# Moving the per-sequence loads of the selected value pages from the sync queue to the GpSimd queue in the decode attention stage

A Trainium2 kernel in raw Bass, reviewed for correctness before it was run.

## The reference

~~~python
import math
import jax, jax.numpy as jnp
from jax import lax
import numpy as np
D_MODEL = 1024
BATCH = 1
SEQ = 1024
DEPTH = 1
DEC_BATCH = 8
DEC_SEQ = 1
PAST_LEN = 2048
PAGE_SIZE = 128
HEAD_DIM = 64
N_HEADS = D_MODEL // HEAD_DIM
NSA_HEADS = N_HEADS // 2
RET_HEADS = N_HEADS - NSA_HEADS
KV_GROUPS = 2
HPG = NSA_HEADS // KV_GROUPS
CMP_BLK = 32
CMP_STRIDE = 16
CMP_HID = 4 * HEAD_DIM
SEL_BLK = 64
SEL_TOPN = 16
WINDOW = 512
Q_BLK = 128
RET_CHUNK = 128
D_FF = ((8 * D_MODEL + 3 * 256 - 1) // (3 * 256)) * 256
NSA_W = NSA_HEADS * HEAD_DIM
KV_W = KV_GROUPS * HEAD_DIM
GATE_W = NSA_HEADS * 3
RET_W = RET_HEADS * HEAD_DIM
IN_COLS = NSA_W + 6 * KV_W + GATE_W + 4 * RET_W
SPLITS = [NSA_W, NSA_W + 6 * KV_W, NSA_W + 6 * KV_W + GATE_W,
          NSA_W + 6 * KV_W + GATE_W + RET_W, NSA_W + 6 * KV_W + GATE_W + 2 * RET_W,
          NSA_W + 6 * KV_W + GATE_W + 3 * RET_W]
ROPE_THETA = 10000.0
RMS_EPS = 1e-6
kernel_name = 'hybrid_nsa_retention_decode_step'
def rmsnorm(x, g):
    xf = x.astype(jnp.float32)
    y = xf * lax.rsqrt(jnp.mean(xf * xf, axis=-1, keepdims=True) + RMS_EPS)
    return (y * g.astype(jnp.float32)).astype(x.dtype)
def rope(x, pos):
    half = HEAD_DIM // 2
    inv = 1.0 / (ROPE_THETA ** (jnp.arange(half, dtype=jnp.float32) / half))
    ang = pos.astype(jnp.float32)[:, None] * inv[None, :]
    cos = jnp.cos(ang)[:, None, :]
    sin = jnp.sin(ang)[:, None, :]
    xf = x.astype(jnp.float32)
    x1, x2 = xf[..., :half], xf[..., half:]
    return jnp.concatenate([x1 * cos - x2 * sin, x2 * cos + x1 * sin], axis=-1).astype(x.dtype)
def masked_softmax(s, mask):
    s = jnp.where(mask, s, -jnp.inf)
    m = jnp.max(s, axis=-1, keepdims=True)
    m = jnp.where(jnp.isfinite(m), m, 0.0)
    e = jnp.where(mask, jnp.exp(s - m), 0.0)
    return e / jnp.maximum(jnp.sum(e, axis=-1, keepdims=True), 1e-30)
def project(h, w_in, pos):
    B, T, _ = h.shape
    p = h @ w_in
    q, kv, gt, rq, rk, rv, rg = jnp.split(p, SPLITS, axis=-1)
    q = rope(q.reshape(B, T, NSA_HEADS, HEAD_DIM), pos)
    kv = kv.reshape(B, T, 3, 2, KV_GROUPS, HEAD_DIM)
    k = rope(kv[:, :, :, 0].reshape(B, T, 3 * KV_GROUPS, HEAD_DIM), pos).reshape(B, T, 3, KV_GROUPS, HEAD_DIM)
    v = kv[:, :, :, 1]
    rows = jnp.stack([k[:, :, 0], v[:, :, 0], k[:, :, 1], v[:, :, 1]], axis=2)
    win = jnp.stack([k[:, :, 2], v[:, :, 2]], axis=2)
    gates = jax.nn.sigmoid(gt.reshape(B, T, NSA_HEADS, 3))
    hs = (B, T, RET_HEADS, HEAD_DIM)
    rq = rope(rq.reshape(hs), pos)
    rk = rope(rk.reshape(hs), pos) * (HEAD_DIM ** -0.5)
    return q, gates, rows, win, rq, rk, rv.reshape(hs), rg.reshape(hs)
def compress(rows, pos_emb, w1, w2):
    L = rows.shape[0]
    nb = (L - CMP_BLK) // CMP_STRIDE + 1
    idx = np.arange(nb)[:, None] * CMP_STRIDE + np.arange(CMP_BLK)[None, :]
    blk = rows[idx] + pos_emb[None, :, None, :]
    blk = blk.transpose(0, 2, 1, 3).reshape(nb, KV_GROUPS, CMP_BLK * HEAD_DIM)
    return jax.nn.gelu(blk @ w1) @ w2
def block_cover(L):
    nb = (L - CMP_BLK) // CMP_STRIDE + 1
    nsel = -(-L // SEL_BLK)
    c0 = np.arange(nb) * CMP_STRIDE
    s0 = np.arange(nsel) * SEL_BLK
    m = (c0[None, :] < s0[:, None] + SEL_BLK) & (c0[None, :] + CMP_BLK > s0[:, None])
    return jnp.asarray(m.astype(np.float32))
def nsa_queries(q, gates, q_pos, kcb, vcb, cover, ks, vs, kw, vw, w_pos):
    Sq = q.shape[0]
    L = ks.shape[0]
    scale = HEAD_DIM ** -0.5
    qg = q.reshape(Sq, KV_GROUPS, HPG, HEAD_DIM)
    nb = kcb.shape[0]
    blk_end = jnp.asarray(np.arange(nb) * CMP_STRIDE + CMP_BLK - 1, jnp.int32)
    s_c = jnp.einsum('sghd,ngd->sghn', qg, kcb).astype(jnp.float32) * scale
    p_c = masked_softmax(s_c, (blk_end[None, :] <= q_pos[:, None])[:, None, None, :])
    o_c = jnp.einsum('sghn,ngd->sghd', p_c.astype(vcb.dtype), vcb)
    imp = jnp.einsum('sghn,jn->sgj', p_c, cover)
    nsel = cover.shape[0]
    j = jnp.arange(nsel)[None, :]
    cur = (q_pos // SEL_BLK)[:, None]
    forced = (j == 0) | (j == cur) | (j == cur - 1)
    valid = j * SEL_BLK <= q_pos[:, None]
    score = jnp.where(forced[:, None], jnp.inf, jnp.where(valid[:, None], imp, -jnp.inf))
    n_top = min(SEL_TOPN, nsel)
    _, idx = lax.top_k(score, n_top)
    tok = (idx[..., None] * SEL_BLK + jnp.arange(SEL_BLK)).reshape(Sq, KV_GROUPS, n_top * SEL_BLK)
    tok_c = jnp.minimum(tok, L - 1)
    g_idx = jnp.arange(KV_GROUPS)[None, :, None]
    k_g = ks[tok_c, g_idx]
    v_g = vs[tok_c, g_idx]
    s_s = jnp.einsum('sghd,sgkd->sghk', qg, k_g).astype(jnp.float32) * scale
    p_s = masked_softmax(s_s, (tok <= q_pos[:, None, None])[:, :, None, :])
    o_s = jnp.einsum('sghk,sgkd->sghd', p_s.astype(v_g.dtype), v_g)
    wmask = (w_pos[None, :] <= q_pos[:, None]) & (w_pos[None, :] > q_pos[:, None] - WINDOW) & (w_pos[None, :] >= 0)
    s_w = jnp.einsum('sghd,wgd->sghw', qg, kw).astype(jnp.float32) * scale
    p_w = masked_softmax(s_w, wmask[:, None, None, :])
    o_w = jnp.einsum('sghw,wgd->sghd', p_w.astype(vw.dtype), vw)
    g = gates.reshape(Sq, KV_GROUPS, HPG, 3).astype(o_c.dtype)
    o = g[..., 0:1] * o_c + g[..., 1:2] * o_s + g[..., 2:3] * o_w
    return o.reshape(Sq, NSA_W)
def nsa_prompt_seq(q, gt, rows, win, cw):
    pk, w1k, w2k, pv, w1v, w2v = cw
    L = q.shape[0]
    kcb = compress(rows[:, 0], pk, w1k, w2k)
    vcb = compress(rows[:, 1], pv, w1v, w2v)
    cover = block_cover(L)
    win_pad = jnp.concatenate([jnp.zeros((WINDOW,) + win.shape[1:], win.dtype), win], axis=0)
    def qblock(i):
        start = i * Q_BLK
        qb = lax.dynamic_slice_in_dim(q, start, Q_BLK, 0)
        gb = lax.dynamic_slice_in_dim(gt, start, Q_BLK, 0)
        wb = lax.dynamic_slice_in_dim(win_pad, start, WINDOW + Q_BLK, 0)
        q_pos = start + jnp.arange(Q_BLK)
        w_pos = start - WINDOW + jnp.arange(WINDOW + Q_BLK)
        return nsa_queries(qb, gb, q_pos, kcb, vcb, cover, rows[:, 2], rows[:, 3], wb[:, 0], wb[:, 1], w_pos)
    return lax.map(qblock, jnp.arange(L // Q_BLK)).reshape(L, NSA_W)
def nsa_sample_seq(q, gt, rows, win_cat, pages, pool, q_pos, w_pos, cw):
    pk, w1k, w2k, pv, w1v, w2v = cw
    past = pool[pages]
    past = past.reshape((-1,) + past.shape[2:])
    full = jnp.concatenate([past, rows], axis=0)
    kcb = compress(full[:, 0], pk, w1k, w2k)
    vcb = compress(full[:, 1], pv, w1v, w2v)
    cover = block_cover(full.shape[0])
    return nsa_queries(q, gt, q_pos, kcb, vcb, cover, full[:, 2], full[:, 3], win_cat[:, 0], win_cat[:, 1], w_pos)
def log_gamma():
    return jnp.log(1.0 - 2.0 ** (-5.0 - jnp.arange(RET_HEADS, dtype=jnp.float32)))
def retention_chunk(state, q, k, v, lg):
    C = q.shape[1]
    i = jnp.arange(C, dtype=jnp.float32)
    diff = i[:, None] - i[None, :]
    causal = diff >= 0
    decay = jnp.where(causal[None], jnp.exp(jnp.where(causal, diff, 0.0)[None] * lg[:, None, None]), 0.0)
    att = jnp.einsum('bihd,bjhd->bhij', q, k) * decay[None]
    o = jnp.einsum('bhij,bjhe->bihe', att, v)
    o = o + jnp.einsum('bihd,bhde->bihe', q, state) * jnp.exp((i + 1.0)[:, None] * lg[None, :])[None, :, :, None]
    k_dec = k * jnp.exp((C - 1.0 - i)[:, None] * lg[None, :])[None, :, :, None]
    state = state * jnp.exp(C * lg)[None, :, None, None] + jnp.einsum('bjhd,bjhe->bhde', k_dec, v)
    return state, o
def retention_prompt(q, k, v, lg):
    B, T, H, d = q.shape
    n = T // RET_CHUNK
    def to_chunks(a):
        return a.reshape(B, n, RET_CHUNK, H, d).transpose(1, 0, 2, 3, 4)
    s0 = jnp.zeros((B, H, d, d), jnp.float32)
    state, o = lax.scan(lambda s, c: retention_chunk(s, c[0], c[1], c[2], lg), s0,
                        (to_chunks(q), to_chunks(k), to_chunks(v)))
    return state, o.transpose(1, 0, 2, 3, 4).reshape(B, T, H, d)
def retention_out(o, g, dtype):
    o = o * lax.rsqrt(jnp.mean(o * o, axis=-1, keepdims=True) + RMS_EPS)
    o = o * jax.nn.silu(g.astype(jnp.float32))
    B, T = o.shape[:2]
    return o.reshape(B, T, RET_W).astype(dtype)
def swiglu(h, wg, wu, wd):
    return (jax.nn.silu(h @ wg) * (h @ wu)) @ wd
def setup_inputs(seed: int = 0) -> dict:
    key = jax.random.key(seed)
    ks = jax.random.split(key, 24)
    n_pages = PAST_LEN // PAGE_SIZE
    n_pool = (DEC_BATCH * n_pages * 5) // 4
    wbuf = min(WINDOW, PAST_LEN)
    f32 = jnp.float32
    def nrm(k, shape, s=1.0):
        return jax.random.normal(k, shape, f32) * s
    page_table = jax.random.permutation(ks[5], n_pool)[: DEC_BATCH * n_pages].reshape(DEC_BATCH, n_pages).astype(jnp.int32)
    return {
        'x_prompt': nrm(ks[0], (BATCH, SEQ, D_MODEL)),
        'x_sample': nrm(ks[1], (DEC_BATCH, DEC_SEQ, D_MODEL)),
        'cache_kv': nrm(ks[2], (DEPTH, n_pool, PAGE_SIZE, 4, KV_GROUPS, HEAD_DIM)),
        'cache_win': nrm(ks[3], (DEPTH, DEC_BATCH, wbuf, 2, KV_GROUPS, HEAD_DIM)),
        'state_ret': nrm(ks[4], (DEPTH, DEC_BATCH, RET_HEADS, HEAD_DIM, HEAD_DIM)),
        'page_table': page_table,
        'ln1': 1.0 + nrm(ks[6], (DEPTH, D_MODEL), 0.02),
        'w_in': nrm(ks[7], (DEPTH, D_MODEL, IN_COLS), D_MODEL ** -0.5),
        'cmp_pos_k': nrm(ks[8], (DEPTH, CMP_BLK, HEAD_DIM), 0.1),
        'cmp_w1_k': nrm(ks[9], (DEPTH, CMP_BLK * HEAD_DIM, CMP_HID), (CMP_BLK * HEAD_DIM) ** -0.5),
        'cmp_w2_k': nrm(ks[10], (DEPTH, CMP_HID, HEAD_DIM), CMP_HID ** -0.5),
        'cmp_pos_v': nrm(ks[11], (DEPTH, CMP_BLK, HEAD_DIM), 0.1),
        'cmp_w1_v': nrm(ks[12], (DEPTH, CMP_BLK * HEAD_DIM, CMP_HID), (CMP_BLK * HEAD_DIM) ** -0.5),
        'cmp_w2_v': nrm(ks[13], (DEPTH, CMP_HID, HEAD_DIM), CMP_HID ** -0.5),
        'w_out': nrm(ks[14], (DEPTH, D_MODEL, D_MODEL), D_MODEL ** -0.5),
        'ln2': 1.0 + nrm(ks[15], (DEPTH, D_MODEL), 0.02),
        'w_gate': nrm(ks[16], (DEPTH, D_MODEL, D_FF), D_MODEL ** -0.5),
        'w_up': nrm(ks[17], (DEPTH, D_MODEL, D_FF), D_MODEL ** -0.5),
        'w_down': nrm(ks[18], (DEPTH, D_FF, D_MODEL), D_FF ** -0.5),
        'ln_f': 1.0 + nrm(ks[19], (D_MODEL,), 0.02),
    }
def reference(x_prompt, x_sample, cache_kv, cache_win, state_ret, page_table, ln1, w_in,
              cmp_pos_k, cmp_w1_k, cmp_w2_k, cmp_pos_v, cmp_w1_v, cmp_w2_v, w_out, ln2,
              w_gate, w_up, w_down, ln_f):
    f32 = jnp.float32
    lg = log_gamma()
    past_len = page_table.shape[1] * PAGE_SIZE
    s_p = x_prompt.shape[1]
    s_s = x_sample.shape[1]
    pos_p = jnp.arange(s_p)
    pos_s = past_len + jnp.arange(s_s)
    win_keep = min(WINDOW, s_p)
    wbuf = cache_win.shape[2]
    w_pos_s = past_len - wbuf + jnp.arange(wbuf + s_s)
    xp, xs = x_prompt, x_sample
    kv_p, kv_s, win_p, win_s, ret_p, ret_s = [], [], [], [], [], []
    for l in range(DEPTH):
        cw = (cmp_pos_k[l], cmp_w1_k[l], cmp_w2_k[l], cmp_pos_v[l], cmp_w1_v[l], cmp_w2_v[l])
        hp = rmsnorm(xp, ln1[l])
        q, gt, rows, win, rq, rk, rv, rg = project(hp, w_in[l], pos_p)
        o_nsa = lax.map(lambda a: nsa_prompt_seq(a[0], a[1], a[2], a[3], cw), (q, gt, rows, win))
        st, o_r = retention_prompt(rq.astype(f32), rk.astype(f32), rv.astype(f32), lg)
        mix = jnp.concatenate([o_nsa, retention_out(o_r, rg, xp.dtype)], axis=-1) @ w_out[l]
        xp = xp + mix
        xp = xp + swiglu(rmsnorm(xp, ln2[l]), w_gate[l], w_up[l], w_down[l])
        kv_p.append(rows)
        win_p.append(win[:, s_p - win_keep:])
        ret_p.append(st.astype(x_prompt.dtype))
        hs = rmsnorm(xs, ln1[l])
        q, gt, rows, win, rq, rk, rv, rg = project(hs, w_in[l], pos_s)
        pool = cache_kv[l]
        win_cat = jnp.concatenate([cache_win[l], win], axis=1)
        o_nsa = lax.map(lambda a: nsa_sample_seq(a[0], a[1], a[2], a[3], a[4], pool, pos_s, w_pos_s, cw),
                        (q, gt, rows, win_cat, page_table))
        st, o_r = retention_chunk(state_ret[l].astype(f32), rq.astype(f32), rk.astype(f32), rv.astype(f32), lg)
        mix = jnp.concatenate([o_nsa, retention_out(o_r, rg, xs.dtype)], axis=-1) @ w_out[l]
        xs = xs + mix
        xs = xs + swiglu(rmsnorm(xs, ln2[l]), w_gate[l], w_up[l], w_down[l])
        kv_s.append(rows)
        win_s.append(win_cat[:, s_s:])
        ret_s.append(st.astype(state_ret.dtype))
    y_prompt = rmsnorm(xp, ln_f)
    y_sample = rmsnorm(xs, ln_f)
    return (y_prompt, y_sample, jnp.stack(kv_p), jnp.stack(kv_s), jnp.stack(win_p), jnp.stack(win_s),
            jnp.stack(ret_p), jnp.stack(ret_s))
_drawn_inputs = setup_inputs
def setup_inputs(seed=0):
    import zlib
    import numpy as np
    out = dict(_drawn_inputs(seed))
    spreads = {}
    factors = {'cmp_pos_k': 24.172, 'cmp_pos_v': 2.735, 'ln2': 4.082, 'ln_f': 8.03}
    for name, (base, spread) in spreads.items():
        noise = np.random.default_rng([zlib.crc32(name.encode()), seed]).standard_normal(out[name].shape)
        drawn = base * np.exp(spread * noise) if base else spread * noise
        out[name] = __import__('jax').numpy.asarray(drawn.astype(out[name].dtype))
    for name, factor in factors.items():
        out[name] = (out[name] * factor).astype(out[name].dtype)
    return out
~~~

## The kernel before

This version passed the check below.

Parts that the change does not touch are left out, as marked.

~~~python
from contextlib import ExitStack
import concourse.bass as bass
import numpy as np
from concourse import mybir
F32 = mybir.dt.float32
F32R = mybir.dt.float32r
BF16 = mybir.dt.bfloat16
I32 = mybir.dt.int32
ALU = mybir.AluOpType
ACT = mybir.ActivationFunctionType
AX = mybir.AxisListType
P = 128
DM = 1024
KT = DM // P
SEQ = 1024
NB_SEQ = 8
PAST = 2048
PAGE = 128
NPOOL = 160
HD = 64
NT = 9
TP = SEQ // P
TOK = SEQ + NB_SEQ
FF = 2816
NF = FF // P
TC = TOK // 3
WIN = 512
EPS = 1e-6
CH = 16
HCH = CH // 2
NEG = -1e30
NSEL = 33
NRANK = 30
TOP = 13
QW, KVW, GW, RW = 512, 768, 24, 512
KV0 = QW
R0 = QW + KVW + GW
CHUNKS = [("ret", i) for i in range(4)] + ["kv", "win", "q"]
NCH = len(CHUNKS)
WIDTH = [512] * 5 + [256 + GW, 512]
NI = NCH * NT
NRAW = 5
NSLOT = 6
FP = 8
PARTS = [(0, 8), (8, 7), (15, 7)]
CORE = P + DM + 256 + 8 * TOK + NSLOT * DM
KEPT = 8 * SEQ + 64 + NT * GW + 8 + 24 + 192
WORDS = CORE + 2 * 8 * TOK + 2 * FP * TOK + 4 * DM
CONST = {}
# ... lines 50 to 77 left out
NCONST = constants().shape[1]
N_EARLY = CONST["causal"][0] - P
N_LATE = CONST["kdec"][0]
class Named:
    pass
class Semaphores:
    def __init__(self, nc, ctx):
        self.nc, self.ctx, self.by_name, self.own_counts = nc, ctx, {}, {}
    def __getitem__(self, name):
        if name not in self.by_name:
            self.by_name[name] = self.ctx.enter_context(self.nc.semaphore(name))
# ... lines 89 to 109 left out
def place_core(nc, ctx):
    core = ctx.enter_context(nc.sbuf_tensor("core", [P, CORE], F32))
    m = Named()
    m.banks = ctx.enter_context(nc.psum_tensor("banks", [P, 8, 512], F32))
# ... lines 114 to 136 left out
def place_hidden(nc, ctx, m):
    halves = ctx.enter_context(nc.sbuf_tensor("hidden", [P, 16 * TOK + 16 * 512], F32R))
# ... lines 139 to 145 left out
def place_retention(nc, ctx, m):
    n = N_EARLY + 8 * 512 + 4 * 512 + 3840 - 2048
    a = Room(ctx.enter_context(nc.sbuf_tensor("retention", [P, n], F32, side="right")), 0)
# ... lines 149 to 156 left out
def place_kept(nc, ctx, m):
    room = Room(ctx.enter_context(nc.sbuf_tensor("kept", [P, KEPT], F32,
# ... lines 159 to 168 left out
def place_keys(nc, ctx, m):
    n = CONST["rope"][1]
    a = Room(ctx.enter_context(nc.sbuf_tensor("keys", [P, n + 4 * 512], F32, side="right")), 0)
# ... lines 172 to 174 left out
def place_mixer(nc, ctx, m):
    arena = ctx.enter_context(nc.sbuf_tensor("arena", [P, WORDS - CORE - KEPT], F32))
# ... lines 177 to 184 left out
    sel = b(4096)
    m.selk, m.selv = (sel[:, 2048 * i:2048 * i + 2048].rearrange("p (h t n) -> p h t n", h=2, t=HCH) for i in range(2))
    w1k = b(4096)
    m.w1 = [w.rearrange("p (k n) -> p k n", k=16) for w in (w1k, w1v)]
# ... lines 189 to 193 left out
    m.cbias = b(4)
    m.pages = b(NB_SEQ * PAST // PAGE).bitcast(I32)
    x = Room(m.pool, 0)
    m.cmpb = x(4096).rearrange("p (h t n) -> p h t n", h=2, t=HCH)
# ... lines 198 to 205 left out
    x = Room(m.lnb, 0)
    m.kcb, m.vcb = [x(128), x(128)], [x(128), x(128)]
    m.PT = x(168)
    m.bst, m.imp, m.blkm, m.pcn = x(40), x(32), x(32), x(128)
# ... lines 210 to 220 left out
def place_feed_forward(nc, ctx, m):
    halves = ctx.enter_context(nc.sbuf_tensor("halves", [P, WORDS - CORE], F32R))
# ... lines 223 to 276 left out
TURN_STEPS = (3, 6)
def stage_project(nc, s, m, io, first, end):
# ... lines 279 to 289 left out
    with nc.Block() as block:
        @block.sync
        def _(sp):
# ... lines 293 to 322 left out
            for n in range(n0, n1):
# ... lines 324 to 337 left out
                if kind == "kv":
                    dst = io.kvp[t * P:(t + 1) * P, :] if t < TP else io.kvs
                    sp.dma_start(dst, slot[0:rows(t), :]).then_inc(out, 16)
                elif kind == "win":
# ... lines 342 to 584 left out
                            last_mm.then_inc(s["w_used"], 1)
                    last_mm.then_inc(s["proj_done"], 1)
                k = n - 1
                if here(k) and turns(k):
                    kind, t = CHUNKS[k // NT], k % NT
                    r = rows(t)
                    pe.wait_ge(s["roped"], k + 1)
                    wait(pe, "tkept", turns_before(k))
                    if n + 1 < NT:
                        pe.wait_ge(s["hT_lo"], 2 * n + 4)
                    if kind == "q":
                        src, cols = m.qp[k % 2], [0, 128, 256, 384]
                    else:
                        src, cols = m.raw[k % NRAW], [256] if kind == "kv" else [0] if kind == "win" else [0, 128]
                    for i, at in enumerate(cols):
                        last = pe.transpose(m.banks[:, 0, P * i:P * i + r], src[0:r, at:at + P], m.ident[0:r, 0:r])
                    last.then_inc(s["tturned"], 1)
                k = n - 2
                if here(k) and is_ret(k):
                    j = ret_before(k)
                    pe.wait_ge(s["tkept"], turns_before(k) + 1)
                    wait(pe, "att_masked", j)
                    for h2 in range(2):
                        at = slice(64 * h2, 64 * h2 + 64)
                        last = pe.matmul(m.banks[:, 1 + h2, 0:P], m.rT[j % 2][at, 1, :], m.rT[j % 2][at, 0, :],
                                         start=True, stop=True)
                    last.then_inc(s["att_done"], 1)
                k = n - 3
                if here(k) and is_ret(k):
                    hp, t, j = CHUNKS[k // NT][1], k % NT, ret_before(k)
                    v = m.raw[k % NRAW][:, 256:384]
                    pe.wait_ge(s["att_masked"], j + 1)
                    pe.wait_ge(s["kd_done"], j + 1)
                    wait(pe, "state_done", j)
                    for h2 in range(2):
                        at = slice(64 * h2, 64 * h2 + 64)
                        o = m.banks[:, 3 + h2, 0:HD]
                        pe.matmul(o, m.att[j % 2][:, h2, :], v[:, at], start=True, stop=(t == 0))
                        if t > 0:
                            pe.matmul(o, m.qd[j % 2][at, :], m.state[hp][at, :], start=False, stop=True)
                    pe.matmul(m.banks[:, 5, 0:P], m.kd[j % 2], v, start=True, stop=True).then_inc(s["o_done"], 1)
STEPS_B = range(NB_SEQ + 3)
SEQS_B = range(NB_SEQ + 1)
def load_prompt_rows(sp, s, m, io):
    sp.dma_start(m.pool[:, 0:HCH * 256].rearrange("p (t n) -> p t n", t=HCH),
                 io.kvp.rearrange("(c t) n -> c t n", t=HCH)[:, :, 0:256]).then_inc(s["cmp_early"], 16)
def chunks_of(q):
    return (SEQ if q == 0 else PAST) // CH
def turn_uses():
    uses = []
    for step in STEPS_B:
        a = step - 1
        if step in SEQS_B:
            uses += [("k", step, i) for i in range(4)]
        if 1 <= a <= NB_SEQ:
            uses += [("s", a, i) for i in range(5)]
        if step in SEQS_B:
            uses += [("v", step, i) for i in range(4)]
    return uses
TURNS = turn_uses()
TURN_AT = {u: i for i, u in enumerate(TURNS)}
def kept_by(count, dve):
    return sum((u[0] == "s") == dve for u in TURNS[:count])
def pad_queries(pool, s, m, t):
    if t >= 2:
        pool.wait_ge(s["c_scores"], 24 * (t - 1))
    for g in range(2):
        at = slice(HD * g, HD * g + HD)
        pool.tensor_copy(m.qz[t % 2][at, :, g, :], m.qT[at, :, P * t:P * t + P]).then_inc(s["c_queries"], 1)
def prepare_attention(pool, s, m):
    for b16, f32 in ((m.identb, m.ident), (m.cmpb16, m.cmp_mask), (m.causalb, m.causal), (m.edgeb, m.edge)):
        pool.tensor_copy(b16, f32).then_inc(s["c_masks"], 1)
    pool.wait_ge(s["b_turned"], TURN_AT["v", NB_SEQ, 3] + 1)
    for t in range(2):
        if t:
            pool.wait_ge(s["c_queries"], 2 * t)
        pool.memset(m.qz[t], 0.0).then_inc(s["c_zeroed"], 1)
        pool.wait_ge(s["c_zeroed"], t + 1)
        pad_queries(pool, s, m, t)
    pool.wait_ge(s["c_queries"], 4)
def stage_sequences(nc, s, m, io):
    wait = s.wait
    NPG = PAST // PAGE
    CMP, SEL, WINC = slice(0, 127), slice(127, 2176), slice(2176, 2688)
    SR = m.SR[0:8, :]
    bst = m.bst[0:8, :]
    NR = NB_SEQ * 8
    S0, S2 = m.S0[0:NR, :], m.S2[0:NR, :]
    S0v, S2v = (v.rearrange("p (d e) -> p d e", d=HD) for v in (S0, S2))
    rq, rk, rv, rg = (m.R4[0:NR, j, :] for j in range(4))
    ro, rk8, prod, qs = (m.rsm[0:NR, HD * j:HD * j + HD] for j in range(4))
    qk, ss, rms, rstd = (m.rst[0:NR, 64 + j:65 + j] for j in range(4))
    def free_turn_bank(eng, i):
        if i >= 2:
            wait(eng, "b_kept_dve", kept_by(i - 1, True))
            wait(eng, "b_kept_act", kept_by(i - 1, False))
    with nc.Block() as block:
        @block.sync
        def _(sp):
            sp.dma_start(m.pages[0:1, :], io.table).then_inc(s["pages_in"], 16)
            for x, done in enumerate(("b_w_first", "b_w_in0")):
                dst, src = (w.rearrange("p (a k) n -> p a k n", a=4)[:, :, 2 * x:2 * x + 2, :] for w in (m.w1[0], io.w1[0]))
                for a in range(4):
                    sp.dma_start(dst[:, a, :, :], src[:, a, :, :]).then_inc(s[done], 16)
            for kv in range(2):
                if kv:
                    sp.dma_start(m.w1[kv], io.w1[kv]).then_inc(s[f"b_w_in{kv}"], 16)
                sp.dma_start(m.w2[kv], io.w2[kv]).then_inc(s[f"b_w_in{kv}"], 16)
                with nc.allow_non_contiguous_dma(reason="the 32 x 64 position rows, turned"):
                    sp.dma_start(m.posT[kv], io.pos[kv]).then_inc(s[f"b_w_in{kv}"], 16)
            sp.dma_start(m.R4[0:NR, :, :], io.ret_rows.rearrange("b h j e -> (b h) j e")).then_inc(s["r_rows_in"], 16)
            sp.dma_start(m.gs[0:8, :, :], io.gate_rows.rearrange("b (r n) -> r b n", r=8)).then_inc(s["gs_in"], 16)
            sp.wait_ge(s["pages_in"], 16)
            def pages(q, dst, lo, n, done):
                for pg, page in enumerate(page_of[q]):
                    half, at = divmod(pg, NPG // 2)
                    sp.dma_start(dst[16 * at:16 * at + 16, half, :, :],
                                 io.pool[bass.ds(page, 1), :, :, lo:lo + n].rearrange("a c t n -> (a c) t n")
                                 ).then_inc(s[done], 16)
            page_of = {}
            def retention_out():
                sp.wait_ge(s["r_o"], 1)
                sp.dma_start(io.ret_out.rearrange("b (h e) -> (b h) e", e=HD), ro).then_inc(s["r_o_out"], 16)
                sp.wait_ge(s["r_new_state"], 1)
                sp.dma_start(io.state_out, S0).then_inc(s["r_state_out"], 16)
                sp.wait_ge(s["r_o_out"], 16)
                sp.dma_start(m.rrow[0:NB_SEQ, :], io.ret_out).then_inc(s["r_o_in"], 16)
            def load_blocks(q):
                if q > NB_SEQ:
                    return
                page_of.pop(q - 3, None)
                page_of[q] = [sp.value_load(m.pages[0:1, x:x + 1], min_val=0, max_val=NPOOL - 1)
                              for x in range(NPG * (q - 1), NPG * q)]
                sp.wait_ge(s["b_grouped"], 2 * q)
                pages(q, m.cmpb, 0, 256, "cmp_in")
            for step in STEPS_B:
                if step == 0:
                    load_blocks(1)
                    sp.dma_start(S0, io.state_in).then_inc(s["r_state_in"], 16)
                    sp.dma_start(m.cst, io.const[:, N_LATE:]).then_inc(s["const_in"], 16)
                elif step == 1:
                    retention_out()
                q = step - 1
                if 1 <= q <= NB_SEQ:
                    wait(sp, "pv_done", q - 1)
                    pages(q, m.selv, 384, 128, "values_in")
                    sp.dma_start(m.winv, io.wins[q - 1, :, :].rearrange("(p t) n -> p t n", t=4)[:, :, 128:256]
                                 ).then_inc(s["values_in"], 16)
                    sp.dma_start(m.vcb[q % 2][127:128, :], io.kvs[q - 1:q, 384:512]).then_inc(s["values_in"], 16)
                q = step
                if 1 <= q <= NB_SEQ:
                    if q >= 2:
                        sp.wait_ge(s["b_turned"], TURN_AT["s", q - 1, 4] + 1)
                    pages(q, m.selk, 256, 128, "keys_in")
                    sp.dma_start(m.wink, io.wins[q - 1, :, :].rearrange("(p t) n -> p t n", t=4)[:, :, 0:128]
                                 ).then_inc(s["keys_in"], 16)
                load_blocks(step + 2)
        @block.gpsimd
        def _(pool):
            pool.wait_ge(s["cmp_early"], 16)
            for q in SEQS_B:
                n = CH if q else HCH
                for kv in range(2):
                    if q:
                        pool.wait_ge(s["cmp_in"], 16 * NPG * q)
                        pool.wait_ge(s["b_turned"], TURN_AT["kv"[kv], q - 1, 3] + 1)
                    pool.tensor_copy(m.cmpg[:, kv, :, 0:n, :],
                                     m.cmpb.rearrange("p h t n -> p (h t) n")[:, 0:n, P * kv:P * kv + P]
                                     .rearrange("p t (g d) -> p g t d", g=2)).then_inc(s["b_grouped"], 1)
            prepare_attention(pool, s, m)
        @block.tensor
        def _(pe):
            def position_bias(kv):
                pe.wait_ge(s[f"b_w_in{kv}"], 48 if kv else 96)
                for k in range(16):
                    last = pe.matmul(m.banks[0:1, 4, 0:256], m.posT[kv][:, k:k + 1], m.w1[kv][:, k, :],
                                     start=(k == 0), stop=(k == 15))
                last.then_inc(s["b_bias"], 1)
                pe.wait_ge(s["b_bias_row"], kv + 1)
                for mt in range(2):
                    last = pe.transpose(m.banks[:, 5, mt:mt + 1], m.brow[0:1, P * mt:P * mt + P], m.ident[0:1, 0:1])
                last.then_inc(s["b_bias"], 1)
            def retention():
                pe.wait_ge(s["b_imp_read"], NB_SEQ)
                for i in range(9):
                    if i >= 2:
                        pe.wait_ge(s["r_kept"], i - 1)
                    if i < 8:
                        hp, half = divmod(i, 2)
                        pe.wait_ge(s["r_gated"], hp + 1)
                        for x in range(4):
                            last = pe.transpose(m.banks[:, 6 + i % 2, P * x:P * x + P],
                                                m.oall[hp][:, 4 * half + x, :], m.ident)
                    else:
                        pe.wait_ge(s["r_o_in"], 16)
                        for x in range(4):
                            last = pe.transpose(m.banks[:, 6 + i % 2, NB_SEQ * x:NB_SEQ * x + NB_SEQ],
                                                m.rrow[0:NB_SEQ, P * x:P * x + P], m.ident[0:NB_SEQ, 0:NB_SEQ])
                    last.then_inc(s["r_turned"], 1)
                pe.wait_ge(s["r_kept"], 9)
            def compress(q, kv):
                nch = chunks_of(q)
                nb = nch - 1
                pe.wait_ge(s["b_grouped"], 2 * q + kv + 1)
                def turn_rows(i):
                    u = TURN_AT["kv"[kv], q, i]
                    free_turn_bank(pe, u)
                    for x in range(4):
                        g, half = divmod(x, 2)
                        if q or half == 0:
                            t = HCH * half + 2 * i
                            src = m.cmpg[:, kv, g, t:t + 2, :].rearrange("p t d -> p (t d)")
                            last = pe.transpose(m.banks[:, u % 2, P * x:P * x + P], src, m.ident)
                    last.then_inc(s["b_turned"], 1)
                turn_rows(0)
                turn_rows(1)
                if kv == 0 and q:
                    compressed(q - 1)
                done = 2 * q + kv
                if q == 0 and kv:
                    pe.wait_ge(s["b_w_in1"], 48)
                wait(pe, "b_gelu", 2 * done)
                for i in range(4):
                    if i in (1, 2):
                        turn_rows(i + 1)
                    if done == 0 and i % 2 == 0:
                        pe.wait_ge(s["b_w_in0" if i else "b_w_first"], 96 if i else 64)
                    pe.wait_ge(s["b_kept_act"], kept_by(TURN_AT["kv"[kv], q, i] + 1, False))
                    for k in (i, 4 + i, 8 + i, 12 + i):
                        for mt in range(2):
                            last = pe.matmul(m.banks[:, 2 + mt, 0:2 * nb], m.w1[kv][:, k, P * mt:P * mt + P],
                                             m.XT[:, k % 8, :, k // 8:k // 8 + nb], start=(k == 0), stop=(k == 15))
                    if i == 0 and kv == 1 and 1 <= q - 1:
                        if 1 <= q - 2:
                            turn_output(q - 2)
                        importance(q - 1)
                last.then_inc(s["b_hidden"], 1)
                if q == 0:
                    position_bias(kv)
                    pe.wait_ge(s["b_bias_kept"], kv + 1)
            def compressed(q):
                nb = chunks_of(q) - 1
                pe.wait_ge(s["b_gelu"], 4 * q + 4)
                wait(pe, "pv_kept", q - 2)
                wait(pe, "pt_kept", q - 2)
                for g in range(2):
                    for mt in range(2):
                        last = pe.matmul(m.banks[64 * g:64 * g + 64, 4, 0:nb], m.w2[0][:, mt, :],
                                         m.G[0][:, mt, nb * g:nb * g + nb], start=(mt == 0), stop=(mt == 1))
                last.then_inc(s["b_kc"], 1)
                for g in range(2):
                    for mt in range(2):
                        last = pe.matmul(m.banks[0:nb, 5, 64 * g:64 * g + 64], m.G[1][:, mt, nb * g:nb * g + nb],
                                         m.w2[1][:, mt, :], start=(mt == 0), stop=(mt == 1))
                last.then_inc(s["b_vc"], 1)
            def values(q):
                pe.wait_ge(s["b_scaled"], q)
                wait(pe, "b_vc_kept", q + 2 if q + 1 <= NB_SEQ else q + 1)
                for i in range(21):
                    last = pe.transpose(m.banks[:, 5, 8 * i:8 * i + 8], SR[:, P * i:P * i + P], m.ident[0:8, 0:8])
                last.then_inc(s["pt_done"], 1)
                if q + 1 <= NB_SEQ:
                    first_keys(q + 1)
                pe.wait_ge(s["pt_kept"], q)
                pe.wait_ge(s["values_in"], 16 * (NPG + 2) * q)
                for i in range(21):
                    v = m.vcb[q % 2] if i == 0 else m.selv[:, (i - 1) // HCH, (i - 1) % HCH, :] if i <= CH else m.winv[:, i - 1 - CH, :]
                    last = pe.matmul(m.banks[0:8, 4, 0:128], m.PT[:, 8 * i:8 * i + 8], v, start=(i == 0), stop=(i == 20))
                last.then_inc(s["pv_done"], 1)
            def turn_output(q):
                pe.wait_ge(s["o_kept"], q)
                pe.transpose(m.banks[:, 5, 0:8], m.osm[0:8, :], m.ident[0:8, 0:8]).then_inc(s["o_turned"], 1)
            def turn_keys(q, i):
                u = TURN_AT["s", q, i]
                free_turn_bank(pe, u)
                for x in range(4):
                    src = m.selk[:, i // 2, 4 * (i % 2) + x, :] if i < 4 else m.wink[:, x, :]
                    last = pe.transpose(m.banks[:, u % 2, P * x:P * x + P], src, m.ident)
                last.then_inc(s["b_turned"], 1)
            def first_keys(q):
                pe.wait_ge(s["keys_in"], 16 * (NPG + 1) * q)
                turn_keys(q, 0)
                turn_keys(q, 1)
            def scores(q):
                if q == 1:
                    first_keys(q)
                for i in range(6):
                    if 1 <= i < 4:
                        turn_keys(q, i + 1)
                    if i == 0:
                        pe.wait_ge(s["b_kc_kept"], q + 1)
                        wait(pe, "b_imp_read", q - 1)
                    if i >= 1:
                        pe.wait_ge(s["b_kept_dve"], kept_by(TURN_AT["s", q, i - 1] + 1, True))
                    wait(pe, "sc_kept", 6 * (q - 1) + i - 1)
                    rhs = m.kcb[q % 2] if i == 0 else m.kselb[:, 512 * i - 512:512 * i] if i < 5 else m.kwb
                    n = 128 if i == 0 else 512
                    pe.matmul(m.banks[0:8, 6 + i % 2, 0:n], m.qbd[:, q - 1, :], rhs, start=True, stop=True
                              ).then_inc(s["sc_done"], 1)
            def importance(q):
                pe.wait_ge(s["b_pc"], q)
                pe.wait_ge(s["sc_kept"], 6 * q)
                pe.matmul(m.banks[0:8, 6, 0:127], m.group[0:8, :], m.pcn[0:8, 0:127], start=True, stop=True
                          ).then_inc(s["b_imp"], 1)
            for step in STEPS_B:
                if step in SEQS_B:
                    compress(step, 0)
                if step == NB_SEQ + 2:
                    retention()
                if 1 <= step - 2 <= NB_SEQ:
                    values(step - 2)
                if 1 <= step - 1 <= NB_SEQ:
                    scores(step - 1)
                if step in SEQS_B:
                    compress(step, 1)
                else:
                    turn_output(step - 2)
                    if step - 1 == NB_SEQ:
                        importance(step - 1)
                if step == NB_SEQ:
                    compressed(step)
        @block.scalar
        def _(act):
            def keep_bias(kv):
                act.wait_ge(s["b_bias"], 2 * kv + 1)
                act.activation(m.brow[0:1, :], m.banks[0:1, 4, 0:256], ACT.Copy).then_inc(s["b_bias_row"], 1)
                act.wait_ge(s["b_bias"], 2 * kv + 2)
                act.activation(m.cbias.rearrange("p (m k) -> p m k", m=2)[:, :, kv], m.banks[:, 5, 0:2], ACT.Copy
                               ).then_inc(s["b_bias_kept"], 1)
                act.wait_ge(s["b_bias_kept"], kv + 1)
            def keep_retention():
                for i in range(9):
                    act.wait_ge(s["r_turned"], i + 1)
                    b = m.banks[:, 6 + i % 2, :]
                    if i < 8:
                        out = m.mixT[:, 4 + i // 2, 512 * (i % 2):512 * (i % 2) + 512]
                    else:
                        out, b = m.mixT[:, 4:8, SEQ:TOK], b[:, 0:32].rearrange("p (k t) -> p k t", k=4)
                    act.activation(out, b, ACT.Copy).then_inc(s["r_kept"], 1)
            def keep_turned(q, kv, parts=range(4)):
                nch = chunks_of(q)
                if 2 * q + kv:
                    act.wait_ge(s["b_hidden"], 2 * q + kv)
                for i in parts:
                    u = TURN_AT["kv"[kv], q, i]
                    act.wait_ge(s["b_turned"], u + 1)
                    act.activation(m.XT.rearrange("p (h j) g c -> p j h g c", h=2)[:, i, :, :, 0:nch],
                                   m.banks[:, u % 2, :].rearrange("p (g c h) -> p h g c", g=2, h=2)[:, :, :, 0:nch],
                                   ACT.Copy).then_inc(s["b_kept_act"], 1)
            def gelu(q, kv):
                nb = chunks_of(q) - 1
                act.wait_ge(s["b_hidden"], 2 * q + kv + 1)
                wait(act, "b_vc", q)
                for mt in range(2):
                    act.activation(m.G[kv][:, mt, 0:2 * nb], m.banks[:, 2 + mt, 0:2 * nb], ACT.Gelu_apprx_tanh,
                                   bias=m.cbias[:, 2 * mt + kv:2 * mt + kv + 1]).then_inc(s["b_gelu"], 1)
            keep_turned(0, 0)
            for hp in range(4):
                act.wait_ge(s["r_sums"], hp + 1)
                act.activation(m.rst[:, 16 * hp:16 * hp + 16], m.rst[:, 16 * hp:16 * hp + 16], ACT.Sqrt,
                               bias=m.small[:, 64:65], scale=1.0 / HD).then_inc(s["r_rms"], 1)
            for step in STEPS_B:
                q = step - 2
                if 1 <= q <= NB_SEQ:
                    act.wait_ge(s["b_win_max"], q)
                    act.activation(SR[:, WINC], SR[:, WINC], ACT.Exp, bias=bst[:, 3:4],
                                   accum_out=bst[:, 4:5]).then_inc(s["b_win_exp"], 1)
                    if step == NB_SEQ + 2:
                        keep_retention()
                    act.wait_ge(s["b_sel_max"], q)
                    act.activation(SR[:, SEL], SR[:, SEL], ACT.Exp, bias=bst[:, 5:6],
                                   accum_out=bst[:, 6:7]).then_inc(s["b_sel_exp"], 1)
                if step == 0:
                    keep_bias(0)
                if step in SEQS_B:
                    gelu(step, 0)
                if step == 2:
                    act.wait_ge(s["r_state_out"], 16)
                q = step - 1
                if 1 <= q <= NB_SEQ:
                    wait(act, "pt_done", q - 1)
                    for i in range(6):
                        act.wait_ge(s["sc_done"], 6 * (q - 1) + i + 1)
                        at, n = (0, 128) if i == 0 else (128 + 512 * (i - 1), 512)
                        act.activation(SR[:, at:at + n], m.banks[0:8, 6 + i % 2, 0:n], ACT.Copy
                                       ).then_inc(s["sc_kept"], 1)
                    if step in SEQS_B:
                        keep_turned(step, 1, range(2))
                    act.wait_ge(s["b_cmp_max"], q)
                    act.activation(SR[:, CMP], SR[:, CMP], ACT.Exp, bias=bst[:, 0:1],
                                   accum_out=bst[:, 1:2]).then_inc(s["b_cmp_exp"], 1)
                q = step
                if q in SEQS_B:
                    nb = chunks_of(q) - 1
                    keep_turned(q, 1, range(2 if 1 <= q - 1 <= NB_SEQ else 0, 4))
                    if q == 0:
                        keep_bias(1)
                    gelu(q, 1)
                    if q + 1 in SEQS_B:
                        keep_turned(q + 1, 0)
                    if q == 0:
                        act.wait_ge(s["r_ssum"], 1)
                        act.activation(rms, ss, ACT.Sqrt, bias=m.small[0:NR, 64:65], scale=1.0 / HD
                                       ).then_inc(s["r_srms"], 1)
                    kc, vc = (m.kcbP, m.vcbP) if q == 0 else (m.kcb[q % 2], m.vcb[q % 2])
                    act.wait_ge(s["b_kc"], q + 1)
                    if q:
                        act.activation(kc[:, 127:128], m.ksnew[:, q - 1:q], ACT.Copy)
                    act.activation(kc[:, 0:nb], m.banks[:, 4, 0:nb], ACT.Copy).then_inc(s["b_kc_kept"], 1)
                    act.wait_ge(s["b_vc"], q + 1)
                    wait(act, "pv_done", q - 2)
                    act.activation(vc[0:nb, :], m.banks[0:nb, 5, 0:128], ACT.Copy).then_inc(s["b_vc_kept"], 1)
        @block.vector
        def _(dve):
# ... lines 999 to 1032 left out
            dve.scalar_tensor_tensor(out=S0, in0=S0, scalar=m.gone[0:NR, :], in1=S2, op0=ALU.mult,
                                     op1=ALU.add).then_inc(s["r_new_state"], 1)
            dve.wait_ge(s["r_new_state"], 1)
            dve.wait_ge(s["r_state_out"], 16)
            dve.wait_ge(s["gs_in"], 16)
# ... lines 1038 to 1056 left out
            for step in STEPS_B:
                q = step - 2
                if 1 <= q <= NB_SEQ:
# ... lines 1060 to 1065 left out
                    dve.wait_ge(s["pt_done"], q)
                    wait(dve, "pv_done", q - 1)
                    dve.tensor_copy(m.PT, m.banks[:, 5, 0:168]).then_inc(s["pt_kept"], 1)
                    if q + 1 <= NB_SEQ:
                        keep_keys(q + 1, range(2))
                    dve.wait_ge(s["pv_done"], q)
                    dve.tensor_copy(m.osm[0:8, :], m.banks[0:8, 4, 0:128]).then_inc(s["o_kept"], 1)
                    if step - 1 > NB_SEQ:
# ... lines 1074 to 1110 left out
UNITS = [(t, hh, g, br) for t in range(TP) for hh in range(4) for g in range(2) for br in range(3)]
PER_TILE = 24
AHEAD = 3
BANK_C = [4, 0, 2]
OBLK = 8
# ... lines 1116 to 1152 left out
TURNS_C, EVENTS_C = attention_events()
# ... lines 1154 to 1332 left out
def load_ffn_weights(sp, s, m, io, phase, g, r, first=0):
    part, what = divmod(phase, 2)
    f0, nf = PARTS[part]
    if what == 0:
        w = (io.w_gate, io.w_up)[r]
        sp.dma_start(m.wstage[r].rearrange("p (k n) -> p k n", k=KT), w[:, :, bass.ds((g + f0) * P, P)]
                     ).then_inc(s[f"ffw_in{r}"], 16)
    else:
        sp.dma_start(m.wstage[r][:, 0:nf * P].rearrange("p (k n) -> p k n", k=nf),
                     io.w_down[:, f0:f0 + nf, bass.ds((g * 2 + r) * P, P)]).then_inc(s[f"ffw_in{r}"], 16)
def stage_mix_out(nc, s, m, io):
    wait = s.wait
# ... lines 1345 to 1458 left out
PAIRS = [n for _, nf in PARTS for n in (nf, KT // 2)][:-1]
PAIR0 = [sum(PAIRS[:i]) for i in range(len(PAIRS) + 1)]
NE = sum(nf for _, nf in PARTS)
GROUPS = [(0, 4), (4, 6), (6, NT)]
def stage_feed_forward(nc, s, m, io):
    wait = s.wait
    tok = [slice(TC * q, TC * q + TC) for q in range(3)]
    ROUNDS = PAIR0[-1]
# ... lines 1467 to 1477 left out
    with nc.Block() as block:
# ... lines 1479 to 1584 left out
        def _(pool):
# ... lines 1586 to 1592 left out
            for phase, n, at, is_e, e_before in ph_pairs:
                with pool.Fori(0, n) as p:
                    split(0, p * 2 + 2 * at + 3, m.wring[0])
                    if is_e:
                        for q in range(3):
                            pool.wait_ge(s["a_hi"], p * 3 + 3 * e_before + q + 1)
                            hi, lo = (x[:, bass.ds(p, 1), tok[q]].rearrange("p f t -> p (f t)") for x in m.aT)
                            rest_to_lo(pool, lo, m.sg[q], hi).then_inc(s["a_lo"], 1)
                    split(1, p * 2 + 2 * at + 4, m.wring[1])
# ... lines 1602 to 1604 left out
        def _(dve):
# ... lines 1606 to 1608 left out
            for phase, n, at, is_e, e_before in ph_pairs:
                with dve.Fori(0, n) as p:
                    if is_e:
                        for q in range(3):
# ... lines 1613 to 1616 left out
                            dve.wait_ge(s["odd_drained"], p * 3 + 3 * at + q + 4)
                            hi = m.aT[0][:, bass.ds(p, 1), tok[q]].rearrange("p f t -> p (f t)")
                            dve.tensor_copy(hi, m.sg[q]).then_inc(s["a_hi"], 1)
                    else:
                        for r in range(2):
                            for q in range(3):
                                y = m.yT[:, bass.ds(p * 2 + r, 1), tok[q]].rearrange("p k t -> p (k t)")
                                b = m.banks[:, 3 * r + q, 0:TC]
                                dve.wait_ge(s["f_mm"], p * 6 + 6 * at + 3 * r + q + 1)
# ... lines 1626 to 1654 left out
def build(nc, x_prompt, x_sample, cache_kv, cache_win, state_ret, page_table, ln1, w_in, cmp_pos_k, cmp_w1_k,
# ... lines 1656 to 1662 left out
    io.kvp = kv_prompt[0, 0].rearrange("t s g d -> t (s g d)")
    io.kvs = kv_sample[0].rearrange("b t s g d -> (b t) (s g d)")
    io.winp = win_prompt[0, 0].rearrange("t s g d -> t (s g d)")
    io.cwin = cache_win[0].rearrange("b t s g d -> b t (s g d)")
# ... lines 1667 to 1678 left out
    io.mid = nc.dram_tensor("mid", (TOK, DM), F32).ap()
    io.gate_rows = nc.dram_tensor("gate_rows", (NB_SEQ, GW), F32).ap()
    io.ret_rows = nc.dram_tensor("ret_rows", (NB_SEQ, 8, 4, HD), F32).ap()
    io.ret_out = nc.dram_tensor("ret_out", (NB_SEQ, 512), F32).ap()
# ... lines 1683 to 1701 left out
_INS = ['x_prompt', 'x_sample', 'cache_kv', 'cache_win', 'state_ret', 'page_table', 'ln1', 'w_in', 'cmp_pos_k',
        'cmp_w1_k', 'cmp_w2_k', 'cmp_pos_v', 'cmp_w1_v', 'cmp_w2_v', 'w_out', 'ln2', 'w_gate', 'w_up', 'w_down',
        'ln_f']
_OUTS = [(1, SEQ, DM), (NB_SEQ, 1, DM), (1, 1, SEQ, 4, 2, HD), (1, NB_SEQ, 1, 4, 2, HD), (1, 1, WIN, 2, 2, HD),
         (1, NB_SEQ, WIN, 2, 2, HD), (1, 1, 8, HD, HD), (1, NB_SEQ, 8, HD, HD)]
def kernel(**inputs):
# ... lines 1708 to 1712 left out
    args = [nc.dram_tensor(n, a.shape, mybir.dt.from_np(a.dtype), kind="ExternalInput").ap() for n, a in arrays.items()]
    args += [nc.dram_tensor(f"out_{i}", s, F32, kind="ExternalOutput").ap() for i, s in enumerate(_OUTS)]
# ... lines 1715 to 1718 left out
~~~

## The change

The sixteen value-page DMAs of each decode sequence leave the sync engine, whose stream already issues the compression blocks, key pages and window rows, and go to the GpSimd engine. GpSimd reads the page numbers itself with `value_load` and issues the loads inside its regrouping loop, one sequence behind. The window values and the newest value row stay on sync under a new semaphore, `last_values_in`, so that each semaphore counts the DMAs of one queue. `values(q)` on the tensor engine waits for both counts.

~~~diff
--- before.py
+++ after.py
@@ -726,12 +726,11 @@
                     retention_out()
                 q = step - 1
                 if 1 <= q <= NB_SEQ:
                     wait(sp, "pv_done", q - 1)
-                    pages(q, m.selv, 384, 128, "values_in")
                     sp.dma_start(m.winv, io.wins[q - 1, :, :].rearrange("(p t) n -> p t n", t=4)[:, :, 128:256]
-                                 ).then_inc(s["values_in"], 16)
-                    sp.dma_start(m.vcb[q % 2][127:128, :], io.kvs[q - 1:q, 384:512]).then_inc(s["values_in"], 16)
+                                 ).then_inc(s["last_values_in"], 16)
+                    sp.dma_start(m.vcb[q % 2][127:128, :], io.kvs[q - 1:q, 384:512]).then_inc(s["last_values_in"], 16)
                 q = step
                 if 1 <= q <= NB_SEQ:
                     if q >= 2:
                         sp.wait_ge(s["b_turned"], TURN_AT["s", q - 1, 4] + 1)
@@ -740,12 +739,27 @@
                                  ).then_inc(s["keys_in"], 16)
                 load_blocks(step + 2)
         @block.gpsimd
         def _(pool):
+            def load_values(q):
+                page = [pool.value_load(m.pages[0:1, x:x + 1], min_val=0, max_val=NPOOL - 1)
+                        for x in range(NPG * (q - 1), NPG * q)]
+                if q == 1:
+                    pool.wait_ge(s["r_new_state"], 1)
+                wait(pool, "pv_done", q - 1)
+                for pg in range(NPG):
+                    half, at = divmod(pg, NPG // 2)
+                    pool.dma_start(m.selv[16 * at:16 * at + 16, half, :, :],
+                                   io.pool[bass.ds(page[pg], 1), :, :, 384:512].rearrange("a c t n -> (a c) t n")
+                                   ).then_inc(s["values_in"], 16)
             pool.wait_ge(s["cmp_early"], 16)
-            for q in SEQS_B:
+            for q in range(NB_SEQ + 2):
+                if q == 1:
+                    pool.wait_ge(s["pages_in"], 16)
+                if q >= 2:
+                    load_values(q - 1)
                 n = CH if q else HCH
-                for kv in range(2):
+                for kv in range(2 if q <= NB_SEQ else 0):
                     if q:
                         pool.wait_ge(s["cmp_in"], 16 * NPG * q)
                         pool.wait_ge(s["b_turned"], TURN_AT["kv"[kv], q - 1, 3] + 1)
                     pool.tensor_copy(m.cmpg[:, kv, :, 0:n, :],
@@ -845,9 +859,10 @@
                 last.then_inc(s["pt_done"], 1)
                 if q + 1 <= NB_SEQ:
                     first_keys(q + 1)
                 pe.wait_ge(s["pt_kept"], q)
-                pe.wait_ge(s["values_in"], 16 * (NPG + 2) * q)
+                pe.wait_ge(s["values_in"], 16 * NPG * q)
+                pe.wait_ge(s["last_values_in"], 32 * q)
                 for i in range(21):
                     v = m.vcb[q % 2] if i == 0 else m.selv[:, (i - 1) // HCH, (i - 1) % HCH, :] if i <= CH else m.winv[:, i - 1 - CH, :]
                     last = pe.matmul(m.banks[0:8, 4, 0:128], m.PT[:, 8 * i:8 * i + 8], v, start=(i == 0), stop=(i == 20))
                 last.then_inc(s["pv_done"], 1)
~~~

## The check

The check is the build for the chip, then a run in the instruction-level simulator with its race detector on. The run must end, and the outputs must be finite and agree with the reference within bounds. The ways it can end:

A. it passes
B. a data race: two accesses to the same memory (SBUF, PSUM or DRAM) that nothing orders, a PSUM bank conflict among them
C. a semaphore race: a wait that different increments can meet, or an increment or clear that is not ordered with a wait and can change what the wait sees
D. deadlock or hang: instructions wait on each other for ever, whether the build finds the cycle, the simulator stops, or the run times out
E. NaN or inf turns up in an output or on the way
F. wrong values: finite, but they differ from the reference by more than the check allows
G. a read of memory that was never written or still holds another tile's data, or an access out of bounds
H. the build refuses the kernel: no space, an operand or instruction that the hardware rules do not allow, or a check of the builder such as low-precision accumulation
I. the chip stops the program with an error

## The review, before the run

**Order of the GpSimd stream (least trusted).** GpSimd's loop previously only regrouped: it copied `cmpb` into `cmpg` and incremented `b_grouped`. Iteration `q` now begins with `load_values(q - 1)`, which contains `wait(pool, "pv_done", q - 1)` on its own argument. Loop iteration q therefore waits for `pv_done` >= q - 2 before its two copies.

- Iteration 2 runs `load_values(1)`. The `pv_done` target is 0, which the wait helper by its use elsewhere treats as no wait. It then waits for `r_new_state`, which the vector engine produces without needing sequence 2. The copies follow and `b_grouped` reaches 6.
- Iteration 3 runs `load_values(2)`, which needs `pv_done` >= 1. That increment comes only from `last.then_inc(s["pv_done"], 1)` in `values(1)`.
- The tensor engine calls `values(step - 2)`, so `values(1)` belongs to step 3. That step first calls `compress(step, 0)`.
- `compress(3, 0)` opens with `pe.wait_ge(s["b_grouped"], 2 * q + kv + 1)`, which needs 7. The seventh increment is the kv=0 copy of GpSimd iteration 3, behind the blocked wait.

GpSimd waits on the tensor engine for `pv_done` = 1, and the tensor engine waits on GpSimd for `b_grouped` = 7. Both streams are in order and neither increment has another source. Sync then blocks too: at step 2, `load_blocks(4)` waits for `b_grouped` >= 8.

The old placement was safe. Sync made the same `pv_done` wait at step 3, but the compression rows of sequence 3 had been requested at step 1 by `load_blocks(step + 2)`, and GpSimd was free to regroup them. Placing the load after the copies of iteration q would remove the cycle.

**Semaphore counts.** `values_in` gains 16 DMAs × 16 = 256 per sequence, and the wait is `16 * NPG * q` = 256q. `last_values_in` gains 2 × 16, and the wait is `32 * q`. Both match. The next sequence's page loads follow `pv_done`, so they cannot fill an earlier count.

**Buffer reuse.** `selv` is read by the matmuls of `values(q)`. Its next load waits for `pv_done`, incremented on the last matmul. `winv` and the last row of `vcb` keep the sync wait. The first load waits for `r_new_state`, as sync did through `retention_out()`, which covers retention scratch sharing the region. The placement lines are not shown, but the DMA reading `S0` was already in flight beside the old load, so `S0` should not overlap.

**Page numbers.** GpSimd waits for `pages_in` at iteration 1, before any `value_load`. Only sixteen page values are held per call. Sync reads the same table and nobody writes it again.

**Shapes and dtypes.** Each page fills `[16, 8, 128]` from columns 384:512, as before, fp32 to fp32, so no cast is involved. The range of ten iterations ends with `load_values(8)` and no copies, so all eight sequences are covered.

**DMA path.** The Trainium skill's DMA page allows plain copies issued from GpSimd. A page is 128 runs of 512 bytes, nothing unusual. `WORDS` comes to 52928 words, about 206.75 KiB per partition, under the roughly 208 KiB left beside the descriptor scratch.

**Numerics.** The arithmetic is unchanged. Values could only differ through ordering, and the run stops before any second sequence's values are loaded.

Chances: A 3%, B 2%, C 1%, D 91%, E 0.5%, F 0.5%, G 1%, H 1%, I 0%.

Forecast: D

## The result

The version deadlocked.

~~~text
DeadlockException: Deadlock detected!
simulate(): machine quiescent with 26 timeline(s) still parked — deadlock:
  core 0 I-11411: parked on SemWait { wait: SyncWait { sync_type: semaphore, id: 156, ant_name: Some("b_turned"), wait_mode: sem_ge_imm, wait_value: Some(30), wait_reg: None }, receive_overhead_ns: 8 }
  core 0 I-11413: parked on DeviceAcquire { device: Engine { engine: Activation, component: WAIT_STAGE }, role: OTHER, parts: DeviceParts { mask: 65535, mode: 0 } }
  core 0 I-11415: parked on DeviceAcquire { device: Engine { engine: Activation, component: WAIT_STAGE }, role: OTHER, parts: DeviceParts { mask: 65535, mode: 0 } }
  core 0 I-11417: parked on DeviceAcquire { device: Engine { engine: Activation, component: WAIT_STAGE }, role: OTHER, parts: DeviceParts { mask: 65535, mode: 0 } }
  core 0 I-11419: parked on DeviceAcquire { device: Engine { engine: Activation, component: WAIT_STAGE }, role: OTHER, parts: DeviceParts { mask: 65535, mode: 0 } }
  core 0 I-11420: parked on DeviceAcquire { device: Engine { engine: Activation, component: WAIT_STAGE }, role: OTHER, parts: DeviceParts { mask: 65535, mode: 0 } }
  core 0 I-11422: parked on DeviceAcquire { device: Engine { engine: Activation, component: WAIT_STAGE }, role: OTHER, parts: DeviceParts { mask: 65535, mode: 0 } }
  core 0 I-11424: parked on DeviceAcquire { device: Engine { engine: Activation, component: WAIT_STAGE }, role: OTHER, parts: DeviceParts { mask: 65535, mode: 0 } }
  core 0 I-11426: parked on DeviceAcquire { device: Engine { engine: Activation, component: WAIT_STAGE }, role: OTHER, parts: DeviceParts { mask: 65535, mode: 0 } }
  core 0 I-11886: parked on SemWait { wait: SyncWait { sync_type: semaphore, id: 194, ant_name: Some("b_win_exp"), wait_mode: sem_ge_imm, wait_value: Some(1), wait_reg: None }, receive_overhead_ns: 7 }
  core 0 I-11888: parked on DeviceAcquire { device: Engine { engine: DVE, component: WAIT_STAGE }, role: OTHER, parts: DeviceParts { mask: 65535, mode: 0 } }
  core 0 I-11890: parked on DeviceAcquire { device: Engine { engine: DVE, component: WAIT_STAGE }, role: OTHER, parts: DeviceParts { mask: 65535, mode: 0 } }
  core 0 I-11892: parked on DeviceAcquire { device: Engine { engine: DVE, component: WAIT_STAGE }, role: OTHER, parts: DeviceParts { mask: 65535, mode: 0 } }
  core 0 I-11894: parked on DeviceAcquire { device: Engine { engine: DVE, component: WAIT_STAGE }, role: OTHER, parts: DeviceParts { mask: 65535, mode: 0 } }
[cut]
~~~

## The repair

A later version passed the same check. Against the failing version:

~~~diff
--- before.py
+++ after.py
@@ -746,23 +746,23 @@
                 if q == 1:
                     pool.wait_ge(s["r_new_state"], 1)
                 wait(pool, "pv_done", q - 1)
                 for pg in range(NPG):
                     half, at = divmod(pg, NPG // 2)
                     pool.dma_start(m.selv[16 * at:16 * at + 16, half, :, :],
                                    io.pool[bass.ds(page[pg], 1), :, :, 384:512].rearrange("a c t n -> (a c) t n")
                                    ).then_inc(s["values_in"], 16)
             pool.wait_ge(s["cmp_early"], 16)
-            for q in range(NB_SEQ + 2):
+            for q in range(NB_SEQ + 3):
                 if q == 1:
                     pool.wait_ge(s["pages_in"], 16)
-                if q >= 2:
-                    load_values(q - 1)
+                if q >= 3:
+                    load_values(q - 2)
                 n = CH if q else HCH
                 for kv in range(2 if q <= NB_SEQ else 0):
                     if q:
                         pool.wait_ge(s["cmp_in"], 16 * NPG * q)
                         pool.wait_ge(s["b_turned"], TURN_AT["kv"[kv], q - 1, 3] + 1)
                     pool.tensor_copy(m.cmpg[:, kv, :, 0:n, :],
                                      m.cmpb.rearrange("p h t n -> p (h t) n")[:, 0:n, P * kv:P * kv + P]
                                      .rearrange("p t (g d) -> p g t d", g=2)).then_inc(s["b_grouped"], 1)
             prepare_attention(pool, s, m)
~~~

## Why

**The fault.** The fault is where `load_values(q - 1)` stands: at the top of GpSimd loop trip q, ahead of that trip's regrouping copies. Its `wait(pool, "pv_done", q - 1)` uses its own argument, so trip q asks for `pv_done` of q - 2 before it copies anything.

**The cycle in code order.**
- GpSimd trips 0, 1 and 2 make two copies each, so `b_grouped` reaches 6. Trip 2 calls `load_values(1)`, whose `pv_done` target is 0.
- Trip 3 calls `load_values(2)`, which waits for `pv_done` >= 1. The copy that makes `b_grouped` 7 stands behind that wait.
- On the tensor engine, step 3 calls `compress(3, 0)` first and `values(1)` after it. `compress(3, 0)` opens with `pe.wait_ge(s["b_grouped"], 2 * q + kv + 1)`, which is 7. The only `pv_done` increment in the printed code is at the end of `values`.

So `compress(3, 0)` waits for a copy that GpSimd holds behind `pv_done`, and GpSimd waits for `values(1)`, which the tensor engine holds behind `compress(3, 0)`.

**The message.** `TURNS` numbers four `k` and four `v` turns for step 0 (0 to 7), the same for step 1 (8 to 15), then for step 2 four `k`, five `s` and four `v` turns (16 to 28). Turn 29 is `("k", 3, 0)`. The parked wait for `b_turned` >= 30 is therefore the first wait for a turn in `keep_turned(3, 0)`, which ScalarE issues late in step 2.

Before that wait, ScalarE passed `b_hidden` >= 6, so the tensor engine had finished `compress(2, 1)` and `b_grouped` had reached 6. Between there and turn 29 stand only the wait for 7 and `free_turn_bank(pe, 29)`. The latter needs 5 VectorE keeps and 23 ScalarE keeps, and `scores(1)` and `compress(2, 1)` already waited for 5 and 24. What is left is `b_grouped`.

VectorE's wait for `b_win_exp` >= 1 follows from this. ScalarE makes that increment in step 3, behind `keep_turned(3, 0)`. Sync stops at `load_blocks(4)` in step 2, which needs `b_grouped` 8.

**The repair.** `if q >= 3:` with `load_values(q - 2)` moves each load one trip later. Trip q now needs `pv_done` >= q - 3. `values(q - 3)` belongs to tensor step q - 1, ahead of `compress(q, 0)` in step q, so the cycle is gone. `values(1)` still gets its pages, because trip 3 issues `load_values(1)` without waiting for `pv_done`.

`range(NB_SEQ + 3)` is needed with it. Otherwise the last trip would be 9, `load_values(8)` would never be issued, and `values(8)` would wait for a `values_in` of 2048 that cannot come (not run).

This is a cure: the order of issue changes and no wait is dropped. The split into `values_in` and `last_values_in` is unchanged and has no part in the fault.

**Not settled.** The printed list is cut before any entry for the tensor engine, GpSimd or sync. Their parked positions are derived from the ScalarE entry and the code.

## On a chip

Yes, a chip would hang the same way: both waits stand in in-order streams and neither increment has another source in the printed code. The Trainium skill's "Debugging Trainium Hangs" names an unsatisfiable set of semaphore waits as a cause of kernel hangs. No chip run is shown.

## The review in hindsight

The forecast was right, and so was the cause. The deciding step was putting two numbers beside each other: trip 3 of GpSimd needs `pv_done` 1 before the seventh `b_grouped` increment, and step 3 of the tensor engine needs `b_grouped` 7 before the `values(1)` that gives `pv_done` 1. The parked wait for `b_turned` >= 30 is the turn that `compress(3, 0)` never made.

The suggested remedy, the load after the copies of the same trip, gives GpSimd the same order of copies and loads as the repair that passed: copies of 2, load of 1, copies of 3, load of 2.

One step was thinner than the rest. That `r_new_state` comes "without needing sequence 2" was stated without a quoted line, and part of the VectorE block is left out. The run bears it out, since `b_hidden` reached 6 and so trip 2 completed.

## What to carry to other kernels

When work moves to another engine's queue, its waits move with it and hold back everything later in that queue. For each such wait, find the instruction that makes the increment, list what stands ahead of it in its own stream, and check that none of that needs, directly or through another engine, an increment now placed behind the moved wait. Work through the first trip in which the wait has a nonzero target: trips 0 to 2 went through here and trip 3 stopped. If a load is shifted a trip later, extend the loop so that the last one is still issued.
